# A change to a kernel

A Trainium2 kernel in raw Bass. Each change is traced through the code before it is run; then its result is given, and at the end why.

## The inputs

From the reference program:

~~~python
D_MODEL = 1024
BATCH = 1
SEQ = 256
DEPTH = 2
GRID_W = 64
CTX_LEN = 256
CHUNK = 128
A_GROUPS = 4
A_W = D_MODEL // 2
A_GROUP_DIM = A_W // A_GROUPS
B_HEAD_DIM = 64
B_W = D_MODEL // 2
B_HEADS = B_W // B_HEAD_DIM
WIN_H = 8
WIN_W = 16
MIX_IN = 2 * A_W + 3 * B_W
MIX_OUT = A_W + B_W
CONV_K = 31
CONV_W = D_MODEL
FFN = 4 * D_MODEL
N_EVEN = (DEPTH + 1) // 2
N_ODD = DEPTH // 2
EPS = 1e-6
NEG = -1e30
DEPTH_2 = 1
HEAD_DIM = 64
MOBA_HEADS = 8
DSA_HEADS = 8
N_HEADS = MOBA_HEADS + DSA_HEADS
MIX_WIDTH = N_HEADS * HEAD_DIM
MOBA_WIDTH = MOBA_HEADS * HEAD_DIM
DSA_WIDTH = DSA_HEADS * HEAD_DIM
MOBA_BLOCK = 256
MOBA_TOPK = 3
IDX_HEADS = 4
IDX_DIM = 64
DSA_TOPK_MAX = 256
N_BUCKETS = 32
MAX_DISTANCE = 4096
PEER_HEADS = 8
PEER_NKEYS = 128
PEER_EXPERTS = PEER_NKEYS * PEER_NKEYS
PEER_DKEY = 256
PEER_TOPK = 16
Q_CHUNK = 128
T_CHUNK = 128
PROJ_WIDTH = 3 * MOBA_WIDTH + 3 * DSA_WIDTH + IDX_HEADS * IDX_DIM + IDX_DIM + IDX_HEADS
_drawn_inputs = setup_inputs
def setup_inputs(seed=0):
    out = dict(first_inputs(seed))
    for name, value in second_inputs(seed + 1).items():
        if name != "x":
            out[name + "_2"] = value
    return out
def setup_inputs(seed=0):
    import zlib
    import numpy as np
    out = dict(_drawn_inputs(seed))
    spreads = {}
    factors = {'ln_v_g': 5.24,
     'b_sp': 2.967,
     'rpb': 8.0,
     'b_pw1': 8.0,
     'b_dw': 6.36,
     'ln_c_g': 4.646,
     'ln_c_b': 8.0,
     'b_pw2': 7.309,
     'b_ada_2': 3.113,
     'norm_attn_2': 6.692,
     'norm_ffn_2': 6.301,
     'norm_final_2': 2.798}
    for name, (base, spread) in spreads.items():
        noise = np.random.default_rng([zlib.crc32(name.encode()), seed]).standard_normal(out[name].shape)
        drawn = base * np.exp(spread * noise) if base else spread * noise
        out[name] = __import__('jax').numpy.asarray(drawn.astype(out[name].dtype))
    for name, factor in factors.items():
        out[name] = (out[name] * factor).astype(out[name].dtype)
    return out
~~~

## The kernel

This version passes the check below. Parts that the changes do not touch are left out, as marked.

~~~python
from contextlib import ExitStack
import concourse.bass as bass
from concourse import mybir
F32 = mybir.dt.float32
F32R = mybir.dt.float32r
U32 = mybir.dt.uint32
ALU = mybir.AluOpType
ACT = mybir.ActivationFunctionType
AX = mybir.AxisListType
NEG = -1e30
GONE = -3e38
EPS = 1e-6
SLOTS, MSLOTS = 4, 2
SPLITS = 3
COLS = [("c", 8), ("cc", 8), ("c2", 8), ("bm0", 48), ("bm1", 48), ("bm2", 48), ("ng", 32), ("lng", 4),
        ("bpw1", 16), ("wdw", 248), ("bdw", 8), ("lcg", 8), ("lcb", 8), ("bpw2", 8), ("na", 8), ("nf", 8), ("fg", 8)]
class Engine:
    def __init__(self, name, eng, sem):
        self.name, self.eng, self.sem, self.n, self.seen = name, eng, sem, 0, {}
    def wait(self, *marks):
        for m in marks:
            if m is None:
                continue
            if isinstance(m, list):
                self.wait(*m)
                continue
            key, sem, v = m
            if self.seen.get(key, 0) < v:
                self.eng.wait_ge(sem, v)
                self.seen[key] = v
    def did(self, ins):
        self.n += 1
        ins.then_inc(self.sem, 1)
        return (self.name, self.sem, self.n)
class Place:
    def __init__(self, ap, name=None, sem=None):
        self.ap, self.name, self.sem, self.n, self.free, self.here, self.read, self.full = ap, name, sem, 0, [], None, [], None
class Rota:
    def __init__(self, places):
        self.places, self.at = places, -1
    def next(self):
        self.at = (self.at + 1) % len(self.places)
        return self.places[self.at]
def program(nc, A, out):
    ctx = ExitStack()
    with ctx:
        def sb(name, shape, dt=F32):
            return ctx.enter_context(nc.sbuf_tensor(name, shape, dt))
        def sem(name):
            return ctx.enter_context(nc.semaphore(name))
        PE = Engine("pe", nc.tensor, sem("s_pe"))
        V = Engine("v", nc.vector, sem("s_v"))
        S = Engine("s", nc.scalar, sem("s_s"))
        G = Engine("g", nc.gpsimd, sem("s_g"))
        SP = Engine("sp", nc.sync, None)
# ... lines 56 to 59 left out
        HID = sb("HID", [128, 7168])
# ... lines 61 to 73 left out
        M = sb("M", [128, 4, 48])
# ... lines 75 to 80 left out
        def esb(name, shape, dt=F32):
            return early.enter_context(nc.sbuf_tensor(name, shape, dt))
        ring = sb("ring", [128, SLOTS + MSLOTS, 2048])
        hH, hL = esb("hH", [128, 8, 256], F32R), esb("hL", [128, 8, 256], F32R)
        XB = esb("XB", [128, 4096], F32R)
        XH = XB[:, 0:2048].rearrange("p (k t) -> p k t", k=8)
        XL = XB[:, 2048:4096].rearrange("p (k t) -> p k t", k=8)
        WB = esb("WB", [128, SPLITS, 2, 1024], F32R)
        def f(ap):
            return ap.bitcast(F32)
# ... lines 91 to 94 left out
        banks = [ctx.enter_context(nc.psum_tensor(f"ps{i}", [128, 512], F32)) for i in range(8)]
        B8 = [Place(b) for b in banks]
        psum6, psum4 = Rota(B8[:6]), Rota(B8[:4])
        use4 = [False]
        def bank():
            return (psum4 if use4[0] else psum6).next()
        OB = B8[6:]
        slots = [Place(ring[:, i, :], f"slot{i}", sem(f"s_slot{i}")) for i in range(SLOTS + MSLOTS)]
        slots, mslots = Rota(slots[:SLOTS]), Rota(slots[SLOTS:])
        n_once = [0]
        def once(dst, src, eng=SP, *marks):
            n_once[0] += 1
            s = sem(f"s_once{n_once[0]}")
            eng.wait(*marks)
            eng.eng.dma_start(dst, src).then_inc(s, 16)
            return (f"once{n_once[0]}", s, 16)
        def load(src, ring=slots):
            p = ring.next()
            SP.wait(*p.free)
            assert p.n == 0 or p.free
            p.n += 16
            nc.sync.dma_start(p.ap, src).then_inc(p.sem, 16)
            p.here = (p.name, p.sem, p.n)
            p.free = []
            return p
# ... lines 120 to 124 left out
        G.wait(g0)
        m_id = G.did(ge.affine_select(out=ident[:], in_=ident[:], compare_op=ALU.not_equal, fill=1.0, base=0,
                                      pattern=[[-1, 128]], channel_multiplier=1))
        S.wait(m_cols)
        m_sc = []
        for i, nm in ((0, "c"), (1, "cc"), (2, "c2")):
            m_sc.append(S.did(se.activation(sc3[:, i, :], col[nm], ACT.Silu)))
        plan = [("w_in", 1, "toks"), ("w_in", 0, "rows"), ("w_in", 2, "rows"), ("w_in", 3, "rows"), ("w_in", 4, "toks"),
                ("w_out", 0, "rows"), ("w_out", 1, "rows")]
        for i in range(2):
            for s in range(9):
                plan += [(f"ff1_{i}", s, "rows")] if s < 8 else []
                plan += [(f"ff2_{i}", s - 1, "down")] if s else []
            if i == 0:
                plan += [("pw1", s, "rows") for s in range(4)] + [("pw2", s, "rows") for s in range(2)]
        plan += [("w_in2", 6, "rows"), ("w_in2", 0, "rows"), ("w_in2", 1, "rows"), ("w_in2", 2, "toks"),
                 ("w_in2", 3, "rows"), ("w_in2", 4, "rows"), ("w_in2", 5, "toks"), ("w_out2", 0, "rows"), ("w_out2", 1, "rows")]
        plan += [("wq", s, "rows") for s in range(4)]
        plan = [(name, i, kind, u) for name, i, kind in plan for u in range(4)]
        splits = Rota([Place(WB[:, i, :, :]) for i in range(SPLITS)])
        ready, slot, pool_helps = [], [None], [True]
        rate = [0, 0]
        def split_next():
            name, i, kind, u = plan.pop(0)
            if u % 2 == 0:
                slot[0] = load(A[name][2 * i + u // 2])
            w = slot[0]
            v = u % 2
            p = splits.next()
            if kind == "toks":
                src, shape = w.ap[:, 1024 * v:1024 * v + 1024], lambda x: x
            elif kind == "rows":
                src, shape = w.ap.rearrange("p (k c) -> p k c", k=8)[:, :, 128 * v:128 * v + 128], \
                    lambda x: x.rearrange("p (k c) -> p k c", k=8)
            else:
                src, shape = w.ap.rearrange("p (k c) -> p k c", k=4)[:, :, 256 * v:256 * v + 256], \
                    lambda x: x.rearrange("p (k c) -> p k c", k=4)
            hi, lo = p.ap[:, 0, :], p.ap[:, 1, :]
            S.wait(w.here, *p.free)
            t = S.did(se.activation(shape(hi), src, ACT.Copy))
            E = G if pool_helps[0] and (u == 3 or (u == 1 and (kind == "down" or name == "wq"))) else V
# ... lines 166 to 171 left out
        def take(name):
            while len(ready) < SPLITS and plan:
                split_next()
            got = ready.pop(0)
            assert got[0] == name
            rate[1] += rate[0]
            while rate[1] >= 1:
                rate[1] -= 1
                mods()
            PE.wait(got[4])
            return got[2], got[3], got[5]
# ... lines 183 to 235 left out
        units = mod_units()
        def mods(n=1):
            for _ in range(n):
                next(units, None)
        nb = [0]
        def rstd(p, scale=1.0):
            i = nb[0] % 2
            nb[0] += 1
            r = rr[:, i, :]
            V.wait(p.full)
            t = V.did(ve.tensor_scalar(r, p.ap[:, 0:256], scale, EPS, ALU.mult, ALU.add))
            p.free = [t]
            S.wait(t)
            t = S.did(se.activation(r, r, ACT.Sqrt))
            V.wait(t)
            t = V.did(ve.reciprocal(r, r))
            return r, t
        sq_free = []
        def moments(src, marks):
            p = bank()
            S.wait(sq_free)
            for kt in range(8):
                S.wait(marks[kt])
                t = S.did(se.activation(sq[:, kt, :], src[:, kt, :], ACT.Square))
                PE.wait(t, m_onesn, *(p.free if kt == 0 else []))
                mm = te.matmul(p.ap[:, 0:256], onesn[:], sq[:, kt, :], start=(kt == 0), stop=(kt == 7))
            p.full = PE.did(mm)
            return p
        def norm(src, marks, a, m_a, b, m_b, hi, lo, stats=None):
            r, t = stats or rstd(moments(src, marks))
            V.wait(t, m_a, sq_free)
            out_marks, his = [], []
# ... lines 268 to 279 left out
            return out_marks
        def norm_plain(src, marks, a, dst):
            r, t = rstd(moments(src, marks))
            V.wait(t)
            return [V.did(ve.scalar_tensor_tensor(out=dst[:, kt, :], in0=src[:, kt, :], scalar=a[:, kt:kt + 1],
                                                  in1=r, op0=ALU.mult, op1=ALU.mult)) for kt in range(8)]
        na = [0]
        def affine(layer, half, g, mark):
            i = na[0] % 6
            na[0] += 1
            V.wait(mark)
            t = V.did(ve.scalar_tensor_tensor(out=ab[:, i, :], in0=M[:, layer, 24 * half + 8:24 * half + 16], scalar=1.0,
                                              in1=g, op0=ALU.add, op1=ALU.mult))
            return ab[:, i, :], t, M[:, layer, 24 * half:24 * half + 8]
        def rows_of(name, outs, tiles=4):
            for m in range(tiles):
                wh, wl, place = take(name)
                for hi, lo, marks, use in outs:
                    p = bank()
                    PE.wait(*p.free)
                    for kt in range(8):
                        PE.wait(marks[kt])
                        c = slice(kt * 128, kt * 128 + 128)
                        te.matmul(p.ap[:, 0:256], wh[:, c], hi[:, kt, :], start=(kt == 0), stop=False)
                        te.matmul(p.ap[:, 0:256], wh[:, c], lo[:, kt, :], start=False, stop=False)
                        mm = te.matmul(p.ap[:, 0:256], wl[:, c], hi[:, kt, :], start=False, stop=(kt == 7))
                    t = PE.did(mm)
                    place.free = [t]
                    p.free = [use(m, p.ap[:, 0:256], t)]
        def toks_of(name, outs):
            bk = [(o, j, bank()) for o in outs for j in range(2)]
            for u in range(4):
                wh, wl, place = take(name)
                for (hi, lo, marks, use), j, p in bk:
                    PE.wait(*(p.free if u == 0 else []))
                    for i in range(2):
                        kt = 2 * u + i
                        PE.wait(marks[kt])
                        c, r = slice(i * 512, i * 512 + 512), slice(j * 128, j * 128 + 128)
                        te.matmul(p.ap[:, :], hi[:, kt, r], wh[:, c], start=(kt == 0), stop=False)
                        te.matmul(p.ap[:, :], hi[:, kt, r], wl[:, c], start=False, stop=False)
                        mm = te.matmul(p.ap[:, :], lo[:, kt, r], wh[:, c], start=False, stop=(kt == 7))
                    t = PE.did(mm)
                    place.free = [t]
                    if u == 3:
                        p.free = [use(j, p.ap[:, :], t)]
        turn = [0]
        def copy(dst, src, t, scale=None):
            turn[0] += 1
            if turn[0] % 2:
                S.wait(t)
                return S.did(se.activation(dst, src, ACT.Copy))
            V.wait(t)
            return V.did(ve.tensor_copy(dst, src))
        x_sums = moments(xT, [m_x] * 8)
        sums_c, sums_x = HID[:, 0:2048], HID[:, 2048:4096]
        prod = [HID[:, 4096:6144], bias[:, 0:2048], bias[:, 2048:4096]]
        t_c = t_x = None
        t_p = [None] * 3
        for kt in range(8):
            if kt == 3:
                x_stats = rstd(x_sums)
            w = load(A["wm0"][kt], mslots if kt in (4, 5) else slots)
            V.wait(w.here, m_sc[0], t_c)
            S.wait(w.here, m_sc[1], t_p[kt % 3])
# ... lines 345 to 354 left out
        def mod0(sums, t, row):
            p = bank()
            PE.wait(t, m_ones, *p.free)
            for j in range(16):
                mm = te.matmul(p.ap[:, j:j + 1], sums[:, j * 128:j * 128 + 128], ones[:, 0:1], start=True, stop=True)
            V.wait(PE.did(mm), m_cols)
            t = V.did(ve.tensor_tensor(M[:, row, 0:16], p.ap[:, 0:16], col["bm0"][:, 0:16], ALU.add))
            p.free = [t]
            return t
# ... lines 364 to 367 left out
        h_m = norm(xT, [m_x] * 8, a, t_a, b, m_M0, hH, hL, x_stats)
# ... lines 369 to 380 left out
        def use(j, ps, t):
            S.wait(t)
            t_gel[j] = S.did(se.activation(gel[:, j, :], ps, ACT.Gelu_apprx_tanh))
            return t_gel[j]
        toks_of("w_in", [(hH, hL, h_m, use)])
        t_u = []
        def use(m, ps, t):
            S.wait(t)
            t_u.append(S.did(se.activation(uT[:, m, :], ps, ACT.Gelu_apprx_tanh)))
            return t_u[-1]
        rows_of("w_in", [(hH, hL, h_m, use)])
        t_gn = []
        def gate_norm():
            for j in range(2):
                gv = gel[:, j, :].rearrange("p (g c) -> p g c", g=4)
                sv = gsq.rearrange("p (g c) -> p g c", g=4)
                mu, var = sums[:, 48:52], sums[:, 52:56]
                V.wait(t_gel[j])
                V.wait(V.did(ve.tensor_reduce(mu, gv, AX.X, ALU.add)))
                V.wait(V.did(ve.tensor_scalar(mu, mu, 1.0 / 128, None, ALU.mult)))
                V.wait(V.did(ve.tensor_tensor(gv, gv, mu.unsqueeze(2).broadcast_to([128, 4, 128]), ALU.subtract)))
                yield
                V.wait(V.did(ve.tensor_tensor(sv, gv, gv, ALU.mult)))
                V.wait(V.did(ve.tensor_reduce(var, sv, AX.X, ALU.add)))
                t = V.did(ve.tensor_scalar(var, var, 1.0 / 128, EPS, ALU.mult, ALU.add))
                yield
                S.wait(t)
                t = S.did(se.activation(var, var, ACT.Sqrt))
                yield
                V.wait(t)
                V.wait(V.did(ve.reciprocal(var, var)))
                t_gn.append(V.did(ve.tensor_tensor(gv, gv, var.unsqueeze(2).broadcast_to([128, 4, 128]), ALU.mult)))
                V.wait(t_gn[-1])
                yield
        gates = gate_norm()
        t_q = []
        def use(m, ps, t):
            t_q.append(copy(qT[:, m, :], ps, t))
            next(gates)
            return t_q[-1]
        rows_of("w_in", [(hH, hL, h_m, use)])
        m_bias = once(bias[:], A["bias1"], SP, t_x)
        m_Mc = mod0(sums_x, t_x, 3)
        V.wait(m_Mc)
        ca, t_ca = ab[:, 5, :], V.did(ve.scalar_tensor_tensor(out=ab[:, 5, :], in0=M[:, 3, 8:16], scalar=1.0,
                                                             in1=col["ng"][:, 0:8], op0=ALU.add, op1=ALU.mult))
        hc_m = norm(cT, [m_c] * 8, ca, t_ca, M[:, 3, 0:8], m_Mc, XH, XL)
        t_k = []
        def keep(dst, marks, c=slice(0, 256)):
            def use(m, ps, t):
                marks.append(copy(dst[:, m, c], ps, t))
                next(gates, None)
                return marks[-1]
            return use
        rows_of("w_in", [(hH, hL, h_m, keep(kT, t_k)), (XH, XL, hc_m, keep(kT, t_k, slice(256, 512)))])
        t_v = []
        def to_cat(base, n, src, t):
            c = slice(n * 128, n * 128 + 128)
            S.wait(t_v)
            s3 = src.rearrange("p (g c) -> p g c", g=4)
            S.wait(t)
            t = S.did(se.activation(XH[:, base:base + 4, c], s3, ACT.Copy))
            V.wait(t)
            t = V.did(ve.tensor_tensor(XL[:, base:base + 4, c], s3, f(XH[:, base:base + 4, c]), ALU.subtract))
            V.wait(t)
            return t
        for _ in gates:
            pass
        mixed, t_mixed = [gm, On], []
        for n in range(2):
            p = bank()
            PE.wait(t_gn[n], m_wsp, *p.free)
            for g in range(4):
                mm = te.matmul(p.ap[:, g * 128:g * 128 + 128], gel[:, n, g * 128:g * 128 + 128],
                               wsp[:, g * 128:g * 128 + 128], start=True, stop=True)
            t = PE.did(mm)
            V.wait(t, m_bsp, t_u)
            for g in range(4):
                t1 = V.did(ve.scalar_tensor_tensor(out=gsq[:, g * 128:g * 128 + 128], in0=p.ap[:, g * 128:g * 128 + 128],
                                                   scalar=col["lng"][:, g:g + 1], in1=bsp[:, g * 128:g * 128 + 128],
                                                   op0=ALU.mult, op1=ALU.add))
            p.free = [t1]
            V.wait(t1)
            t = V.did(ve.tensor_tensor(mixed[n].rearrange("p (g c) -> p g c", g=4), gsq.rearrange("p (g c) -> p g c", g=4),
                                       uT[:, :, n * 128:n * 128 + 128], ALU.mult))
            t_mixed.append(t)
            V.wait(t)
        toks_of("w_in", [(hH, hL, h_m, keep(vN[:, 0:2, :], t_v, slice(0, 512))),
                         (XH, XL, hc_m, keep(vN[:, 2:4, :], t_v, slice(0, 512)))])
        t_cat = []
        def attend(units, keys, q_of, k_of, v_of, score, base, marks, step=lambda: None):
            st, done, due = {}, [], []
            use4[0] = True
            PE.wait(m_id, marks)
            def head(i):
                n, h = units[i]
                nk = keys(n)
                p = bank()
                PE.wait(*p.free)
                t = PE.did(te.matmul(p.ap[:, 0:nk], q_of(n, h), k_of(h, nk), start=True, stop=True))
                Pb = P2[:, i % 2, 0:nk]
                prev = st.get(i - 2)
                V.wait(t, prev and prev["t_tr"])
                S.wait(t, prev and prev["t_tr"])
                ts = score(n, h, p.ap, Pb)
                p.free = list(ts)
                V.wait(ts)
                ng = sums[:, 16 + i % 16:17 + i % 16]
                t = V.did(ve.tensor_reduce(ng, Pb, AX.X, ALU.max, negate=True))
                S.wait(t)
                t = S.did(se.activation(Pb, Pb, ACT.Exp, bias=ng, accum_out=sums[:, 8 * n + h:8 * n + h + 1]))
                st[i] = {"t_p": t}
            def turned(i):
                n, h = units[i]
                nk = keys(n)
                p = bank()
                PE.wait(st[i]["t_p"], *p.free)
                for j in range(nk // 128):
                    mm = te.transpose(p.ap[:, j * 128:j * 128 + 128], P2[:, i % 2, j * 128:j * 128 + 128], ident[:])
                t = PE.did(mm)
                st[i]["t_tr"] = t
                eng = V if i % 2 else S
                eng.wait(t, st[i - 2]["t_o"] if i >= 2 else None)
                if i % 2:
                    t = V.did(ve.tensor_copy(PT2[:, i % 2, 0:nk], p.ap[:, 0:nk]))
                else:
                    t = S.did(se.activation(PT2[:, i % 2, 0:nk], p.ap[:, 0:nk], ACT.Copy))
                p.free = [t]
                st[i]["t_pt"] = t
            def summed(i):
                n, h = units[i]
                nj = keys(n) // 128
                o = B8[4 + 2 * n + h // 4]
                PE.wait(st[i]["t_pt"], *(o.free if h % 4 == 0 else []))
                for j in range(nj):
                    mm = te.matmul(o.ap[:, h % 4 * 128:h % 4 * 128 + 128], PT2[:, i % 2, j * 128:j * 128 + 128], v_of(h, j),
                                   start=(j == 0), stop=(j == nj - 1))
                t = PE.did(mm)
                st[i]["t_o"] = t
                return t if h == 7 else None
            def out(i, t):
                n = units[i][0]
                V.wait(t, st[i]["t_p"], done)
                t1 = V.did(ve.reciprocal(sums[:, 8 * n:8 * n + 8], sums[:, 8 * n:8 * n + 8]))
                V.wait(t1)
                for q in range(2):
                    ov = B8[4 + 2 * n + q].ap.rearrange("p (a z) -> p a z", a=2)
                    o4 = On[:, q * 256:q * 256 + 256].rearrange("p (a z) -> p a z", a=2)
                    r4 = sums[:, 8 * n + 4 * q:8 * n + 4 * q + 4].rearrange("p (a b) -> p a b", a=2)
                    for b in range(2):
                        t1 = V.did(ve.tensor_tensor(o4[:, :, 64 * b:64 * b + 64], ov[:, :, 192 * b:192 * b + 64],
                                                    r4[:, :, b:b + 1].broadcast_to([128, 2, 64]), ALU.mult))
                    B8[4 + 2 * n + q].free = [t1]
                p = bank()
                PE.wait(t1, *p.free)
                for j in range(4):
                    mm = te.transpose(p.ap[:, j * 128:j * 128 + 128], On[:, j * 128:j * 128 + 128], ident[:])
                t = to_cat(base, n, p.ap, PE.did(mm))
                p.free = [t]
                done.append(t)
            for i in range(len(units) + 2):
                if i < len(units):
                    head(i)
                if 1 <= i <= len(units):
                    turned(i - 1)
                if due:
                    out(*due.pop())
                if i >= 2:
                    t = summed(i - 2)
                    if t:
                        due.append((i - 2, t))
                if i == len(units) + 1:
                    out(*due.pop())
                step()
            use4[0] = False
            return done
        V.wait(m_bias)
        bv = bias.rearrange("p (h n k) -> p h n k", h=8, n=2)
        def score(n, h, ps, Pb):
            t2 = S.did(se.activation(Pb[:, 256:512], ps[:, 256:512], ACT.Copy, scale=0.125))
            V.wait(t2)
            t1 = V.did(ve.scalar_tensor_tensor(out=Pb[:, 0:256], in0=ps[:, 0:256], scalar=0.125, in1=bv[:, h, n, :],
                                               op0=ALU.mult, op1=ALU.add))
            return [t1, t2]
        r0 = lambda h: 64 * (h % 2)
        steps = [0]
        def aside():
            if steps[0] in (2, 4):
                n = steps[0] // 2 - 1
                t_cat.append(to_cat(0, n, mixed[n], t_mixed[n]))
            steps[0] += 1
            if steps[0] % 2:
                mods()
        t_cat += attend([(n, h) for n in range(2) for h in range(8)], lambda n: 512,
                        lambda n, h: qT[r0(h):r0(h) + 64, h // 2, n * 128:n * 128 + 128],
                        lambda h, nk: kT[r0(h):r0(h) + 64, h // 2, :],
                        lambda h, j: vN[:, j, h // 2 * 128:h // 2 * 128 + 128], score, 4, t_q + t_k + t_v,
                        aside)
        t_attn1 = V.n
        x_m = [m_x] * 8
        def residual(kt0, gate, m_g):
            def use(m, ps, t):
                kt = kt0 + m
                V.wait(t, m_g, x_m[kt])
                x_m[kt] = V.did(ve.scalar_tensor_tensor(out=xT[:, kt, :], in0=ps, scalar=gate[:, kt:kt + 1],
                                                        in1=xT[:, kt, :], op0=ALU.mult, op1=ALU.add))
                return x_m[kt]
            return use
        while (0, 2) not in m_M:
            mods()
        for b in range(2):
            rows_of("w_out", [(XH, XL, [t_cat] * 8, residual(4 * b, M[:, 0, 16:24], m_M[(0, 2)]))])
        relu = HID[:, 0:2048].rearrange("p (b m t) -> p b m t", b=2, m=4)
        def mlp(layer, g, w1, w2, mod_rate):
            a, t_a, b = affine(layer, 1, g, [m_M[(layer, 3)], m_M[(layer, 4)]])
            h_m = norm(xT, x_m, a, t_a, b, m_M[(layer, 3)], hH, hL)
            use4[0] = True
            rate[0] = mod_rate
# ... lines 599 to 602 left out
            def tail():
                if tails:
                    s, m, hi, lo, r, t = tails.pop(0)
                    S.wait(t)
                    t = S.did(se.activation(hi[:, m, :], r, ACT.Copy))
                    V.wait(t)
                    t_h[(s, m)] = V.did(ve.tensor_tensor(lo[:, m, :], r, f(hi[:, m, :]), ALU.subtract))
# ... lines 610 to 639 left out
                def use(m, ps, t):
                    r = relu[:, s % 2, m, :]
                    S.wait(t, down_done.get(s - 2), t_h.get((s - 2, m)))
                    t_ps = S.did(se.activation(r, ps, ACT.Relu))
                    G.wait(t_ps)
                    t = G.did(ge.tensor_tensor(r, r, r, ALU.mult))
                    tail()
                    tails.append((s, m, hi, lo, r, t))
                    return t_ps
# ... lines 649 to 659 left out
        h_m = norm(xT, x_m, a, t_a, b, m_M[(1, 0)], hH, hL)
# ... lines 661 to 673 left out
        ON_V, ON_POOL, ON_PE = (1, 2, 3, 4), (0,), (5, 6, 7)
        def conv_v(kt):
            V.wait(g_m[kt])
            t = V.did(ve.tensor_scalar(yc[:, kt, :], yp[:, kt, 0:256], wdw[:, 0, kt:kt + 1], col["bdw"][:, kt:kt + 1],
                                       ALU.mult, ALU.add))
            yield True
            for k in range(1, 31):
                V.wait(t)
                t = V.did(ve.scalar_tensor_tensor(out=yc[:, kt, :], in0=yp[:, kt, k:k + 256], scalar=wdw[:, k, kt:kt + 1],
                                                  in1=yc[:, kt, :], op0=ALU.mult, op1=ALU.add))
                if k == 30:
                    y_m[kt] = t
                yield k < 30
        chains, begun = [], set()
        def pump(n):
            for _ in range(n):
                for kt in ON_V:
                    if len(chains) < 2 and kt not in begun and g_m[kt] is not None:
                        begun.add(kt)
                        chains.append(conv_v(kt))
                if not chains:
                    return
                c = chains.pop(0)
                if next(c):
                    chains.append(c)
        def conv_pool(kt):
            G.wait(g_m[kt])
            G.wait(G.did(ge.tensor_scalar(yc[:, kt, :], yp[:, kt, 0:256], wdw[:, 0, kt:kt + 1], col["bdw"][:, kt:kt + 1],
                                          ALU.mult, ALU.add)))
            for k in range(1, 31):
                G.wait(G.did(ge.tensor_scalar(ctmp, yp[:, kt, k:k + 256], wdw[:, k, kt:kt + 1], None, ALU.mult)))
                t = G.did(ge.tensor_tensor(yc[:, kt, :], yc[:, kt, :], ctmp, ALU.add))
                G.wait(t)
            y_m[kt] = t
        taken = [0]
        def use(m, ps, t):
            i = taken[0]
            taken[0] += 1
            kt = i // 2
            if i % 2 == 0:
                S.wait(t, g_m[kt - 4] if kt >= 4 else None)
                g_m[kt] = None
                sig[kt] = S.did(se.activation(sg[:, kt % 4, :], ps, ACT.Sigmoid, bias=col["bpw1"][:, 8 + kt:9 + kt]))
                pump(4)
                return sig[kt]
            V.wait(t, sig[kt], t_pad)
            t = V.did(ve.scalar_tensor_tensor(out=yp[:, kt, 15:271], in0=ps, scalar=col["bpw1"][:, kt:kt + 1],
                                              in1=sg[:, kt % 4, :], op0=ALU.add, op1=ALU.mult))
            g_m[kt] = t
            if kt in ON_POOL:
                conv_pool(kt)
            pump(4)
            return t
# ... lines 727 to 748 left out
        order = sorted(range(8), key=lambda k: (k in ON_PE, k in ON_V, k))
# ... lines 750 to 771 left out
            def use(m, ps, t):
                kt = 4 * b + m
                S.wait(t, t_gb)
                t = S.did(se.activation(tmp[:, kt, :], ps, ACT.Identity, bias=ab[:, 4, kt:kt + 1], scale=M[:, 1, 16 + kt:17 + kt]))
                V.wait(t, x_m[kt])
                x_m[kt] = V.did(ve.tensor_tensor(xT[:, kt, :], xT[:, kt, :], tmp[:, kt, :], ALU.add))
                return t
# ... lines 779 to 786 left out
        h_m = norm(xT, x_m, a, t_a, b, m_M[(2, 0)], hH, hL)
# ... lines 788 to 790 left out
        mq, mk, mv, dq, dk, dv = tr(parts[0]), tr(parts[1]), nat(parts[2]), tr(parts[3]), tr(parts[4]), nat(parts[5])
# ... lines 792 to 801 left out
        def use(m, ps, t):
            if m < 2:
                t_iq.append(copy(iq[:, m, :], ps, t))
                return t_iq[-1]
            S.wait(t)
            t1 = S.did(se.activation(sq[:, 0, :], ps, ACT.Square))
            t2 = S.did(se.activation(ik, ps, ACT.Copy))
            t_iq.append(t2)
            q = bank()
            PE.wait(t1, *q.free)
            q.full = PE.did(te.matmul(q.ap[:, 0:256], onesn[:], sq[:, 0, :], start=True, stop=True))
            r, t = rstd(q, 8.0)
            V.wait(t, t2)
            t_iq.append(V.did(ve.tensor_tensor(ik, ik, r, ALU.mult)))
            return t2
        rows_of("w_in2", [(hH, hL, h_m, use)], 3)
        wh, wl, place = take("w_in2")
        for j in range(2):
# ... lines 820 to 822 left out
            for kt in range(8):
                c = slice(kt * 128, kt * 128 + 4)
                te.matmul(p.ap[:, 0:4], hH[:, kt, r], wh[:, c], start=(kt == 0), stop=False)
                te.matmul(p.ap[:, 0:4], hH[:, kt, r], wl[:, c], start=False, stop=False)
                mm = te.matmul(p.ap[:, 0:4], hL[:, kt, r], wh[:, c], start=False, stop=(kt == 7))
            t = PE.did(mm)
            place.free = [t]
            V.wait(t)
            t_iq.append(V.did(ve.tensor_scalar(iw[:, j, :], p.ap[:, 0:4], 0.5, None, ALU.mult)))
            p.free = [t_iq[-1]]
        def pick(n):
            nk = 128 * (n + 1)
            for h in range(4):
                yield
                p = bank()
                PE.wait(t_iq, *p.free)
                t = PE.did(te.matmul(p.ap[:, 0:nk], iq[r0(h):r0(h) + 64, h // 2, n * 128:n * 128 + 128],
                                     ik[r0(h):r0(h) + 64, 0:nk], start=True, stop=True))
                V.wait(t, t_iq)
                to = sco if h == 0 else tmp
                t = V.did(ve.tensor_scalar(to[:, 0:nk], p.ap[:, 0:nk], 0.0, iw[:, n, h:h + 1], ALU.max, ALU.mult))
                p.free = [t]
                V.wait(t)
                if h:
                    V.wait(V.did(ve.tensor_tensor(sco[:, 0:nk], sco[:, 0:nk], tmp[:, 0:nk], ALU.add)))
            G.wait(("v", V.sem, V.n))
            t = G.did(ge.affine_select(out=sco[:, 0:nk], in_=sco[:, 0:nk], compare_op=ALU.is_ge, fill=NEG, base=n * 128,
                                       pattern=[[-1, nk]], channel_multiplier=1))
            V.wait(t)
            cur = sco
            for _ in range(8):
                yield
                V.wait(V.did(ve.max(m8, cur[:, 0:nk])))
                V.wait(V.did(ve.match_replace(left[:, 0:nk], m8, cur[:, 0:nk], GONE)))
                cur = left
            V.wait(V.did(ve.tensor_tensor(left[:, 0:nk], left[:, 0:nk], sco[:, 0:nk], ALU.is_equal)))
            t = V.did(ve.tensor_scalar(pen[:, n, 0:nk], left[:, 0:nk], NEG, None, ALU.mult))
            t_pick.append(t)
            V.wait(t)
        t_m, t_d = [], []
        for dst, marks, kind in ((mq, t_m, rows_of), (mk, t_m, rows_of), (mv, t_m, toks_of),
                                 (dq, t_d, rows_of), (dk, t_d, rows_of), (dv, t_d, toks_of)):
            kind("w_in2", [(hH, hL, h_m, keep(dst, marks, slice(0, 256) if kind is rows_of else slice(0, 512)))])
        mods(400)
        slots.places += mslots.places
        V.wait(m_bias2)
        b2 = bias.rearrange("p (h k) -> p h k", h=16)
        def score(n, h, ps, Pb):
            nk = 128 * (n + 1)
            return [V.did(ve.scalar_tensor_tensor(out=Pb, in0=ps[:, 0:nk], scalar=0.125, in1=b2[:, h, 256 - nk:256],
                                                  op0=ALU.mult, op1=ALU.add))]
        order = [(n, h) for n in range(2) for h in range(8)]
        t_pick = []
        picks = (None for n in range(2) for _ in pick(n))
        def pick_on():
            next(picks, None)
            next(picks, None)
        t_cat = attend(order, lambda n: 128 * (n + 1),
                       lambda n, h: mq[r0(h):r0(h) + 64, h // 2, n * 128:n * 128 + 128],
                       lambda h, nk: mk[r0(h):r0(h) + 64, h // 2, 0:nk],
                       lambda h, j: mv[:, j, h // 2 * 128:h // 2 * 128 + 128], score, 0, t_m, pick_on)
        for _ in picks:
            pass
        def score(n, h, ps, Pb):
            nk = 128 * (n + 1)
            V.wait(V.did(ve.scalar_tensor_tensor(out=Pb, in0=ps[:, 0:nk], scalar=0.125, in1=b2[:, 8 + h, 256 - nk:256],
                                                 op0=ALU.mult, op1=ALU.add)))
            return [V.did(ve.tensor_tensor(Pb, Pb, pen[:, n, 0:nk], ALU.add))]
        t_cat += attend(order, lambda n: 128 * (n + 1),
                        lambda n, h: dq[r0(h):r0(h) + 64, h // 2, n * 128:n * 128 + 128],
                        lambda h, nk: dk[r0(h):r0(h) + 64, h // 2, 0:nk],
                        lambda h, j: dv[:, j, h // 2 * 128:h // 2 * 128 + 128], score, 4, t_d)
        t_att = ("v", V.sem, V.n)
        for b in range(2):
            rows_of("w_out2", [(XH, XL, [t_cat] * 8, residual(4 * b, M[:, 2, 16:24], m_M[(2, 2)]))])
        subk = bias[:, 0:2048].rearrange("p (j n) -> p j n", j=16)
        nfrow = bias[:, 2048:3072]
        a, t_a, b = affine(2, 1, col["nf"], [m_M[(2, 4)]])
        h_m = norm(xT, x_m, a, t_a, b, m_M[(2, 3)], hH, hL)
        hN = cT.rearrange("p k t -> p (k t)").rearrange("p (j c) -> p j c", j=2)
        pq = HID[:, 0:4096].rearrange("p (j t) -> p j t", j=16)
# ... lines 904 to 907 left out
        af, ag = acc.rearrange("p a c -> p (a c)"), On
        st = af[:, 0:256].rearrange("p (j k) -> p j k", j=16)
        ix = af[:, 256:512].bitcast(U32).rearrange("p (j k) -> p j k", j=16)
        ixf = af[:, 512:768].rearrange("p (j k) -> p j k", j=16)
# ... lines 912 to 937 left out
        def scores(n, h):
            p = bank()
            PE.wait(t_pq, m_sub, *p.free)
            for k in range(2):
                j = 2 * h + k
                mm = te.matmul(p.ap[:, k * 128:k * 128 + 128], pq[:, j, n * 128:n * 128 + 128], subk[:, j, :],
                               start=True, stop=True)
            S.wait(PE.did(mm))
            t = S.did(se.activation(sS[n][:, 2 * h:2 * h + 2, :], p.ap[:, 0:256].rearrange("p (k n) -> p k n", k=2), ACT.Copy))
            p.free = [t]
            t_sc[(n, h)] = t
        def best16(vals, idx, src, work):
            V.wait(V.did(ve.max(vals[:, 0:8], src)))
            V.did(ve.max_index(idx[:, 0:8], vals[:, 0:8], src))
            V.wait(V.did(ve.match_replace(work, vals[:, 0:8], src, GONE)))
            V.wait(V.did(ve.max(vals[:, 8:16], work)))
            t = V.did(ve.max_index(idx[:, 8:16], vals[:, 8:16], work))
            V.wait(t)
            return t
        def route(n, h):
# ... lines 958 to 962 left out
            c3 = cand.rearrange("p (a b) -> p a b", a=16)
            V.wait(V.did(ve.tensor_tensor(c3, st[:, 2 * h, :].unsqueeze(2).broadcast_to([128, 16, 16]),
                                          st[:, 2 * h + 1, :].unsqueeze(1).broadcast_to([128, 16, 16]), ALU.add)))
            V.wait(t_g.get("last"))
# ... lines 967 to 991 left out
        def routed(n, h):
            while (n, h) not in t_eu:
                next(routes, None)
        t_gath = {}
        LOT = 2
        def gather(n, h, k0):
            got = []
            G.wait(t_eu[(n, h)])
            for k in range(k0, k0 + LOT):
                r = rows.next()
                G.wait(*r.free)
                r.n += 16
                nc.gpsimd.indirect_dma_start(r.ap, None, A["uv"], bass.IndirectOffsetOnAxis(ap=eu[:, h, k:k + 1], axis=0))\
                    .then_inc(r.sem, 16)
                r.here = (r.name, r.sem, r.n)
                got.append(r)
            return got
        def dot(n, h, k0, got):
            V.wait(t_nat)
            for i, r in enumerate(got):
                V.wait(r.here)
                t = V.did(ve.tensor_tensor_reduce(r.ap[:, 0:1024], r.ap[:, 0:1024], hN[:, n, :], 1.0, 0.0, ALU.mult, ALU.add,
                                                  dots[:, h, k0 + i:k0 + i + 1]))
            t_gath[h] = t
            S.wait(t)
            t = S.did(se.activation(dots[:, h, k0:k0 + LOT], dots[:, h, k0:k0 + LOT], ACT.Gelu))
            return t
# ... lines 1019 to 1054 left out
        rows = Rota([])
        def add_rows(aps_free):
            at = rows.at + 1
            for ap, free in aps_free:
                assert free
                i = len(rows.places)
                rows.places.insert(at, Place(ap, f"row{i}", sem(f"s_row{i}")))
                rows.places[at].free = free
                at += 1
        lots = [(n, h, k0) for n in range(2) for h in range(8) for k0 in range(0, 16, LOT)]
        queue = []
        def ask():
            n, h, k0 = lots.pop(0)
            routed(n, h)
            queue.append((n, h, k0, gather(n, h, k0)))
        def dotted():
            g = queue.pop(0)
            pending.append((*g, dot(*g)))
        def behind():
            n, h, k0, got, t = pending.pop(0)
            t = mix(n, h, k0, got, t)
            if h == 7 and k0 == 16 - LOT:
                fin.append(finish(n, t))
        def more_rows():
            got = [slots.places[(at[0] + i) % len(slots.places)] for i in range(LOT)]
            at[0] += LOT
            add_rows([(p.ap, p.free) for p in got])
            ask()
        t_pq, t_nat, pending, fin, at = [], [], [], [], []
        use4[0] = True
# ... lines 1085 to 1087 left out
        for s in range(4):
            def use(m, ps, t):
                t_pq.append(copy(pq[:, 4 * s + m, :], ps, t))
                t = t_pq[-1]
                if m % 2:
                    scores(0, 2 * s + m // 2)
                if (s, m) >= (0, 2) and (s, m) < (3, 0):
                    next(routes)
                if (s, m) == (1, 3):
                    at.append(slots.at - 2)
                    routed(0, 0)
                    more_rows()
                if (s, m) in ((2, 1), (3, 1)):
                    more_rows()
                if (s, m) == (3, 0):
                    dotted()
                if (s, m) == (3, 2):
                    behind()
                    dotted()
                if (s, m) == (3, 3):
                    ask()
                return t
# ... lines 1110 to 1112 left out
            for j in range(2):
                for q in range(2):
                    p = bank()
                    PE.wait(m_idr, *p.free)
                    for k in range(4):
                        PE.wait(h_m[4 * q + k])
                        o = p.ap[:, k * 128:k * 128 + 128]
                        te.matmul(o, hH[:, 4 * q + k, j * 128:j * 128 + 128], identr[:], start=True, stop=False)
# ... lines 1121 to 1155 left out
def kernel(**inputs):
# ... lines 1157 to 1160 left out
    def column(v):
        return v.reshape(-1, 128).T
    def streamed(w):
        n = w.shape[1] // 512
        return np.ascontiguousarray(w.reshape(4, 2, 128, n, 512).transpose(3, 0, 2, 1, 4).reshape(4 * n, 128, 1024)
                                    .reshape(n, 2, 2, 128, 1024).transpose(0, 1, 3, 2, 4).reshape(2 * n, 128, 2048))
    def tiled(w, c=256):
        k, n = w.shape
        return np.ascontiguousarray(w.reshape(k // 128, 128, n // c, c).transpose(2, 1, 0, 3).reshape(n // c, 128, k // 128 * c))
    def units(w):
        return np.ascontiguousarray(w.reshape(4, 2, 128, 6, 1024).transpose(3, 0, 2, 1, 4).reshape(24, 128, 2048))
    def channels(v):
        return np.ascontiguousarray(v[0].T.reshape(8, 128, 256).transpose(1, 0, 2))
# ... lines 1174 to 1187 left out
    def blocks(w, kinds):
        return np.concatenate([(tiled if k == "r" else streamed)(w[:, 512 * i:512 * i + 512]) for i, k in enumerate(kinds)])
# ... lines 1190 to 1202 left out
    arr["w_out2"] = tiled(x["w_out_2"][0])
# ... lines 1204 to 1221 left out
    aps = {k: nc.dram_tensor(f"in_{k}", v.shape, mybir.dt.from_np(v.dtype), kind="ExternalInput").ap() for k, v in arr.items()}
    out = nc.dram_tensor("out_0", (1, 256, 1024), F32, kind="ExternalOutput").ap()
# ... lines 1224 to 1227 left out
~~~

## The check

Each version is built for the chip and then run in the instruction-level simulator with its race detector on. The run must end, and the outputs must be finite and agree with the reference within bounds. A version can fail by a data race, a semaphore race, a deadlock, NaN or inf, wrong values, a read of memory that it has not written, or a refusal by the build. The simulator fills memory that was never written with NaN and refuses most reads of bytes that still belong to an earlier tile. The race detector takes semaphore waits and drains, with what follows from them, as order. Queue order serves between TensorE's matmuls and transposes, except in the row-tile case below; on another engine it does not order a compute instruction's write after an earlier compute instruction's read, whatever the distance. It also counts as data races, when nothing orders them, two engines on one PSUM bank and 32-partition quadrant, reads included; two matmuls from different row tiles of one tiling mode into one bank and quadrant; and two Pool instructions in which different Q7 cores both read or both write the same 16 partitions, the cores being counted from each operand's start partition. A wait on an engine's compute instruction covers its earlier compute instructions. Most reads of SBUF or PSUM bytes last written under another tensor's name are refused, padding included.

## Change 1, to the kernel above

~~~diff
--- before.py
+++ after.py
@@ -138,7 +138,7 @@
             if i == 0:
                 plan += [("pw1", s, "rows") for s in range(4)] + [("pw2", s, "rows") for s in range(2)]
         plan += [("w_in2", 6, "rows"), ("w_in2", 0, "rows"), ("w_in2", 1, "rows"), ("w_in2", 2, "toks"),
-                 ("w_in2", 3, "rows"), ("w_in2", 4, "rows"), ("w_in2", 5, "toks"), ("w_out2", 0, "rows"), ("w_out2", 1, "rows")]
+                 ("w_in2", 5, "toks"), ("w_in2", 3, "rows"), ("w_in2", 4, "rows"), ("w_out2", 0, "rows"), ("w_out2", 1, "rows")]
         plan += [("wq", s, "rows") for s in range(4)]
         plan = [(name, i, kind, u) for name, i, kind in plan for u in range(4)]
         splits = Rota([Place(WB[:, i, :, :]) for i in range(SPLITS)])
@@ -413,6 +413,7 @@
                 V.wait(t_gn[-1])
                 yield
         gates = gate_norm()
+        beside = [gates]
         t_q = []
         def use(m, ps, t):
             t_q.append(copy(qT[:, m, :], ps, t))
@@ -429,7 +430,7 @@
         def keep(dst, marks, c=slice(0, 256)):
             def use(m, ps, t):
                 marks.append(copy(dst[:, m, c], ps, t))
-                next(gates, None)
+                next(beside[0], None)
                 return marks[-1]
             return use
         rows_of("w_in", [(hH, hL, h_m, keep(kT, t_k)), (XH, XL, hc_m, keep(kT, t_k, slice(256, 512)))])
@@ -468,9 +469,8 @@
         toks_of("w_in", [(hH, hL, h_m, keep(vN[:, 0:2, :], t_v, slice(0, 512))),
                          (XH, XL, hc_m, keep(vN[:, 2:4, :], t_v, slice(0, 512)))])
         t_cat = []
-        def attend(units, keys, q_of, k_of, v_of, score, base, marks, step=lambda: None):
-            st, done, due = {}, [], []
-            use4[0] = True
+        def attending(done, units, keys, q_of, k_of, v_of, score, base, marks, step=lambda: None):
+            st, due = {}, []
             PE.wait(m_id, marks)
             def head(i):
                 n, h = units[i]
@@ -552,6 +552,12 @@
                 if i == len(units) + 1:
                     out(*due.pop())
                 step()
+                yield
+        def attend(*args):
+            use4[0] = True
+            done = []
+            for _ in attending(done, *args):
+                pass
             use4[0] = False
             return done
         V.wait(m_bias)
@@ -860,11 +866,11 @@
             t_pick.append(t)
             V.wait(t)
         t_m, t_d = [], []
-        for dst, marks, kind in ((mq, t_m, rows_of), (mk, t_m, rows_of), (mv, t_m, toks_of),
-                                 (dq, t_d, rows_of), (dk, t_d, rows_of), (dv, t_d, toks_of)):
+        t_pick = []
+        picks = (None for n in range(2) for _ in pick(n))
+        beside[0] = picks
+        for dst, marks, kind in ((mq, t_m, rows_of), (mk, t_m, rows_of), (mv, t_m, toks_of), (dv, t_d, toks_of)):
             kind("w_in2", [(hH, hL, h_m, keep(dst, marks, slice(0, 256) if kind is rows_of else slice(0, 512)))])
-        mods(400)
-        slots.places += mslots.places
         V.wait(m_bias2)
         b2 = bias.rearrange("p (h k) -> p h k", h=16)
         def score(n, h, ps, Pb):
@@ -872,17 +878,21 @@
             return [V.did(ve.scalar_tensor_tensor(out=Pb, in0=ps[:, 0:nk], scalar=0.125, in1=b2[:, h, 256 - nk:256],
                                                   op0=ALU.mult, op1=ALU.add))]
         order = [(n, h) for n in range(2) for h in range(8)]
-        t_pick = []
-        picks = (None for n in range(2) for _ in pick(n))
-        def pick_on():
-            next(picks, None)
-            next(picks, None)
-        t_cat = attend(order, lambda n: 128 * (n + 1),
-                       lambda n, h: mq[r0(h):r0(h) + 64, h // 2, n * 128:n * 128 + 128],
-                       lambda h, nk: mk[r0(h):r0(h) + 64, h // 2, 0:nk],
-                       lambda h, j: mv[:, j, h // 2 * 128:h // 2 * 128 + 128], score, 0, t_m, pick_on)
-        for _ in picks:
-            pass
+        t_cat = []
+        first = attending(t_cat, order, lambda n: 128 * (n + 1),
+                          lambda n, h: mq[r0(h):r0(h) + 64, h // 2, n * 128:n * 128 + 128],
+                          lambda h, nk: mk[r0(h):r0(h) + 64, h // 2, 0:nk],
+                          lambda h, j: mv[:, j, h // 2 * 128:h // 2 * 128 + 128], score, 0, t_m, lambda: next(picks, None))
+        beside[0] = (None for _ in iter(lambda: (next(first, None), next(first, None)), 0))
+        use4[0] = True
+        for dst in (dq, dk):
+            rows_of("w_in2", [(hH, hL, h_m, keep(dst, t_d))])
+        mods(400)
+        slots.places += mslots.places
+        for g in (first, picks):
+            for _ in g:
+                pass
+        use4[0] = False
         def score(n, h, ps, Pb):
             nk = 128 * (n + 1)
             V.wait(V.did(ve.scalar_tensor_tensor(out=Pb, in0=ps[:, 0:nk], scalar=0.125, in1=b2[:, 8 + h, 256 - nk:256],
~~~

### Trace

1. The hunks in order.
 - Plan: the four units of `("w_in2", 5, "toks")` move ahead of blocks 3 and 4.
 - `beside = [gates]`: a cell that holds a generator. It touches no memory.
 - `keep`: `next(gates, None)` becomes `next(beside[0], None)`, called inside every `use`.
 - `attend` becomes the generator `attending(done, ...)` with a `yield` per step. A wrapper `attend` sets and clears `use4[0]`.
 - `picks` is created before the projections and put in `beside[0]`. dv is projected after mv. `mods(400)` and the slot merge move down.
 - The first attention becomes `first`, advanced two steps per `use` while dq and dk are projected under `use4[0] = True`, so on PSUM banks 0 to 3 (`psum4`). Its step advances `picks` once. The rest is drained afterwards.

2. Plan order against consumption. Takes go block 6 (three tiles plus the single `take("w_in2")`), then mq 0, mk 1, mv 2, dv 5, dq 3, dk 4. The new plan is 6, 0, 1, 2 toks, 5 toks, 3 rows, 4 rows. `got[0] == name` checks only the name, but kinds and indices also match. The DRAM array is indexed by block number, so its layout does not depend on the plan order. Closed.

3. Old callers of `keep`. For kT and vN, `beside[0]` is still `gates`, which is exhausted by `for _ in gates: pass` before vN. The wrapper `attend(*args)` passes all nine positional arguments and `step`. The first program's attention and the last one therefore issue what they issued before. Closed.

4. Are the generators started too early? `attending` runs nothing until its first `next`, so `PE.wait(m_id, marks)` sees `t_m` after mq, mk and mv are filled. `score` is bound as an argument, so its later redefinition does not reach `first`. `pick` reads `t_iq`, complete by then, and `t_pick` exists before the first `next`. `iter(lambda: ..., 0)` calls the lambda once per `next`, giving two steps, and a tuple never equals 0. The definitions of `sco`, `left`, `pen` and the rest lie in omitted lines, so their possible aliases cannot be judged.

5. Banks while `picks` runs beside mq, mk, mv and dv. These use `psum6`. In `rows_of`, the outer bank is b and `pick` takes b+1 inside `use`. Then `p.free = [use(...)]` sets b, and the next tile takes b+2. In `toks_of` two banks are held (b, b+1) and the two calls, which fall in the max loop, take none. A held bank is not handed out again. Closed.

6. How far has `picks` come when dq starts? `pick(n)` yields 4 times over heads and 8 times over the max loop, 12 in all. Calls from `keep`: mq 4, mk 4, mv 2 (only at u == 3, j = 0 and 1), dv 2, so 12. Call 13 finishes `pick(0)` and stops at the first yield of `pick(1)`. Calls 14, 15, 16 and 17 do heads 0 to 3 of `pick(1)`, and each takes one bank. Step i of `first` makes call 13+i, so steps 1 to 4 each take a bank in `step()`.

7. First dq tile, m = 0, with banks numbered relative to its own. The outer tile holds bank 0; `copy` C0 reads it. `p.free` of bank 0 is still old, since it is assigned only when `use` returns.
 - Step 0: head(0) takes bank 1, with score0 and the reduce on Vector and exp0 on Scalar; `bank1.free = [score0]`. Call 13 takes none.
 - Step 1: head(1) takes bank 2, with score1 and exp1. turned(0) takes bank 3 after `PE.wait(st[i]["t_p"], ...)`, that is exp0; its copy T0 runs on Scalar. Call 14 takes bank 0, the held one.
 Is the matmul of call 14 ordered after C0? exp0 was issued after C0 on Scalar, and it waits for a Vector reduce issued after C0 on Vector. A wait on it covers C0 on either engine. The suspicion about this write closes by `PE.wait(st[i]["t_p"], *p.free)`.

8. The marks left behind are a separate matter. `pick` sets `bank0.free` to its Vector `tensor_scalar` K0, and on return `p.free = [use(m, p.ap[:, 0:256], t)]` overwrites that with C0. K0's read of bank 0 is thus forgotten by the place.

9. Second dq tile, m = 1. The omitted lines might let `take` advance units that use banks, but `take` runs before the outer `bank()`, so relative numbers inside `use` hold. Without such a call the outer tile takes bank 1 and waits score0. `use` issues C1, which reads bank 1 on Scalar or Vector by the parity of `turn`. Bank 1's `free` is still [score0].
 - Step 2: head(2) takes bank 2 and waits score1. turned(1) takes bank 3, waiting exp1 and T0. There is no `out`, as `due` is empty. summed(0) waits T0 and the old marks of bank index 4. Call 15 takes bank 0 and waits `t_iq` and C0.
 - Step 3: head(3) calls `bank()`, the fourth since the outer one, and gets bank 1 again.

10. Does anything order head(3)'s matmul after C1? Its wait is `PE.wait(*p.free)` with [score0], long met. Other TensorE waits since C1 was issued: score1, exp1, T0, C0. All four were issued before C1: exp1 and T0 in step 1, score1 in step 1, C0 in tile 0. Waits from `take` came before C1 existed. exp2, which would cover C1 on either engine, is first waited for by turned(2), after head(3). The matmul writes columns 0 to 127 of bank 1 (n = 0, nk = 128) while C1 may be reading columns 0 to 255. Nothing orders them. The PSUM page of the Trainium skill says such a pair, TensorE writing and Scalar or Vector reading one bank and quadrant, is a collision and is not arbitrated.

11. The forgotten K0 bites one step sooner. Call 15's matmul in step 2 goes to bank 0, whose `free` is [C0]. K0 was issued on Vector after score1 and the reduce before exp1, so none of score1, exp1, T0 or C0 covers it. That is a second unordered write against a Vector read, with no shift from `take` assumed. The fault of step 10 does not need that assumption: four inner calls from the outer bank always wrap a rota of four.

12. Remaining places. Later tiles without picks take head, turned, head, turned. The fourth call lands on the held bank, but turned waits an exp issued after the copy, and the following summed waits the turned copy. An `out` (at step 10, after h == 7) adds one more bank and disturbs that balance again. Deadlock: every mark waited for belongs to an instruction already issued, so no cycle appears. `mods(400)` still precedes the slot merge. The operands are the same instructions on the same engines.

13. Forecast. The plan order, the generators and the mark lists hold up. The rota of four banks does not, since a held bank is reissued with stale marks and its newer marks are then overwritten. The first unordered pairs come in the second dq tile: call 15's matmul against K0, then head(3)'s matmul against C1. Both are fixed by the issue order and do not depend on timing. The version should be reported as a data race on a PSUM bank before values are compared.

Verdict before the run: it fails with a data race (chance of passing: 4 in 100).

### Result

The version failed with a data race.

~~~text
PsumBankConflict: PSUM bank conflict (core 0): PE WRITE(ps2) and the earlier DVE READ(ps2) both use PSUM bank 2, partitions 0-31, and nothing orders them: the earlier instruction is DVE instruction #808 and engine PE is only synchronized with DVE instructions through #807.
Prior Instruction I-9957 : DVE TensorScalarPtr wait:S[s_pe]>=413 out=[dt.float32@cT_set:[[2048, 128], [1, 256]]] in=[dt.float32@ps2_set:[[512, 128], [1, 256]], 0, dt.float32@sums_set+44:[[64, 128], [1, 1]]] op0=AluOpType.max reverse0=False op1=AluOpType.mult reverse1=False apply_transpose=False is_tensor_scalar_addr=False is_scalar_tensor_tensor=False is_tensor_tensor_scan=False negate_second_output=False  update:S[s_v]++1
Current Instruction I-10006 :  PE Matmult out=[dt.float32@ps2_set:[[512, 128], [1, 256]]] in=[dt.float32@HID_set+465408:[[7168, 64], [1, 256]], dt.float32@HID_set+465024:[[7168, 64], [1, 128]]] start_tensor_calc=True stop_tensor_calc=True tile_size=(64, 128) tile_position=(64, 0)  update:S[s_pe]++1
~~~

## Trying a fix

Step 11 names this pair: the prior TensorScalarPtr, DVE #808, is K0 reading ps2 for `pick(1)`, head 0; the PE write is head 1's matmul, synchronized with DVE only through #807. A repair can record the outer bank's mark before `beside[0]` advances, so nothing is stale or overwritten.

~~~diff
--- before.py
+++ after.py
@@ -292,4 +292,5 @@
                                               in1=g, op0=ALU.add, op1=ALU.mult))
             return ab[:, i, :], t, M[:, layer, 24 * half:24 * half + 8]
+        resume = []
         def rows_of(name, outs, tiles=4):
             for m in range(tiles):
@@ -307,4 +308,6 @@
                     place.free = [t]
                     p.free = [use(m, p.ap[:, 0:256], t)]
+                    while resume:
+                        next(resume.pop(), None)
         def toks_of(name, outs):
             bk = [(o, j, bank()) for o in outs for j in range(2)]
@@ -324,4 +327,6 @@
                     if u == 3:
                         p.free = [use(j, p.ap[:, :], t)]
+                        while resume:
+                            next(resume.pop(), None)
         turn = [0]
         def copy(dst, src, t, scale=None):
@@ -431,5 +436,5 @@
             def use(m, ps, t):
                 marks.append(copy(dst[:, m, c], ps, t))
-                next(beside[0], None)
+                resume.append(beside[0])
                 return marks[-1]
             return use
~~~

The copy's mark is stored on the outer bank before any side step can call `bank()`. A wrapped rota then waits for that copy, and the mark of a later inner read stays on the place, which closes the pairs of steps 10 and 11. In `toks_of` the second held bank is not reached by one inner call. The risk left is scratch shared in left-out lines between `mods`, `picks` and `first`, which this race may have hidden. Chance of passing: 77 in 100.

The patched version passed the check.

The run confirms that the patched version passes; it was not run on a chip. The patch cures the fault: `resume` advances the side work only after `p.free` is set, so later marks stay. The printed issue order is unchanged, and nothing of the change is given up except the unordered overlaps. No run tested the `toks_of` hunk alone. The aliases named as a risk rest on left-out lines. The printed code shows no other place to mend.

## Why change 1 failed

The deciding rule is the checker's: two engines on one PSUM bank and quadrant need an order, reads included. The rota itself gives that order only through the marks in `p.free`. Where no other wait covers the access, as exp0 does in step 7, its mark has to be in place before the bank can be handed out again, and must not be replaced by an older one. Before the change, `pick` ran with no outer bank held. The Trainium skill's PSUM page calls such an overlap an unarbitrated collision with wrong data, so a chip is exposed too; the overlap on silicon is not run.

The trace in hindsight. Steps 8 and 11 decided it, and they hold. Recounts agree: 12 yields and 12 calls before dq, and call 14 is h = 0 of `pick(1)`.

Steps 9 and 11 both assumed that `take` does not move the rota, which rests on left-out lines; the message, with call 14's read and call 15's write both on ps2, agrees with it. Step 10's fault did not need that assumption.

Step 10's second fault, head(3) against C1, was not reached by the failing run. The patched version does not have it: C1 is in `p.free` before head(3) asks for the bank. Step 4's doubt about aliases of `sco` and `pen` is not settled by the failure; the run of the patched version raised no objection.

To carry over. When a callback that runs while a bank is held gains other work that draws from the same rota, count the draws against the rota's size and check that the outer `p.free` assignment does not overwrite marks set by the nested work, unless another wait already gives the order.
